# A change to a kernel

A Trainium2 kernel in Tile. Each change is traced through the code before it is run; then its result is given, and at the end why.

## The inputs

From the reference program:

~~~python
D_MODEL = 1024
BATCH = 1
SEQ = 512
DEPTH = 2
N_A_LAYERS = DEPTH // 2
N_B_LAYERS = DEPTH - N_A_LAYERS
Q_BLOCK = 128
NEG_INF = -1e30
NORM_EPS = 1e-6
NSA_HEADS = 16
NSA_GROUPS = 4
NSA_HPG = NSA_HEADS // NSA_GROUPS
NSA_DH = 64
CMP_BLOCK = 32
CMP_STRIDE = 16
CMP_HIDDEN = 256
SLC_BLOCK = 64
SLC_TOP = 16
WINDOW = 512
FORCE_SCORE = 1e4
NSA_IN_WIDTH = NSA_HEADS * NSA_DH + 6 * NSA_GROUPS * NSA_DH + 3 * NSA_HEADS
MLA_HEADS = 8
QK_NOPE = 128
QK_ROPE = 64
MLA_V = 128
Q_LORA = 384
KV_LORA = 256
ROPE_THETA = 10000.0
FFN_HIDDEN = -(-8 * D_MODEL // (3 * 256)) * 256
kernel_name = 'yoco_nsa_mla_hybrid'
_gather_bg = jax.vmap(jax.vmap(lambda src, idx: src[idx]))
~~~

The reference program's inputs, by name, type and shape:

~~~text
x: float32 [1, 512, 1024]
a_attn_norm: float32 [1, 1024]
a_w_in: float32 [1, 1024, 2608]
a_q_norm: float32 [1, 64]
a_kcmp_norm: float32 [1, 64]
a_kslc_norm: float32 [1, 64]
a_kwin_norm: float32 [1, 64]
a_cmp_pos_k: float32 [1, 32, 64]
a_cmp_pos_v: float32 [1, 32, 64]
a_cmp_k_w1: float32 [1, 2048, 256]
a_cmp_k_b1: float32 [1, 256]
a_cmp_k_w2: float32 [1, 256, 64]
a_cmp_v_w1: float32 [1, 2048, 256]
a_cmp_v_b1: float32 [1, 256]
a_cmp_v_w2: float32 [1, 256, 64]
a_w_out: float32 [1, 1024, 1024]
kv_norm: float32 [1024]
kv_w_a: float32 [1024, 320]
kv_c_norm: float32 [256]
kv_w_b: float32 [256, 2048]
kv_k_norm: float32 [192]
b_attn_norm: float32 [1, 1024]
b_w_q_a: float32 [1, 1024, 384]
b_q_a_norm: float32 [1, 384]
b_w_q_b: float32 [1, 384, 1536]
b_q_norm: float32 [1, 192]
b_w_out: float32 [1, 1024, 1024]
ffn_norm: float32 [2, 1024]
ffn_w_gate_up: float32 [2, 1024, 5632]
ffn_w_down: float32 [2, 2816, 1024]
~~~

## The kernel

This version passes the check below. Parts that the changes do not touch are left out, as marked.

~~~python
from contextlib import ExitStack
import numpy as np
import concourse.bass as bass
import concourse.tile as tile
from concourse import mybir
F32 = mybir.dt.float32
F32R = mybir.dt.float32r
AF = mybir.ActivationFunctionType
ALU = mybir.AluOpType
PSUM = bass.MemoryType.PSUM
P = 128
T = 512
NT = T // P
D = 1024
NC = D // P
# ... lines 16 to 18 left out
DH = 64
MH = 8
NOPE = 128
ROPE = 64
QL = 384
KVL = 256
# ... lines 25 to 27 left out
VECS = [("at", 8), ("f0", 8), ("f1", 8), ("kv", 8), ("ba", 8), ("kvc", 2), ("qa", 3), ("kn", 1), ("qn", 1),
# ... lines 29 to 37 left out
NSA_BANKS = {"S": ("x", 4), "acc": ("x", 4), "pt": ("pt", 3), "pv": ("pv", 1)}
# ... lines 39 to 47 left out
    def tile(self, shape, dtype, **kw):
        n = int(np.prod(shape[1:]))
        t = self.pool.tile([shape[0], -(-n // ALIGN) * ALIGN], dtype, **kw)[:, :n]
        if len(shape) == 2:
            return t
        names = "abcdef"[:len(shape) - 1]
        return t.rearrange(f"p ({' '.join(names)}) -> p {' '.join(names)}", **dict(zip(names, shape[1:])))
class Weights:
# ... lines 56 to 64 left out
    def raw(self, w, k0, nk, c0, n, gain=None, eng="dve"):
        ap = w[k0 * P:(k0 + nk) * P, c0:c0 + n].rearrange("(k p) n -> p k n", p=P)
        self.raws.append((ap, nk, n, None if gain is None else gain[:, k0:k0 + nk], eng))
        return len(self.raws) - 1
    def piece(self, key, r, k0, nk, c0, n):
        self.pieces.append((key, r, k0, nk, c0, n))
    def _dma(self):
        ap, nk, n, gain, eng = self.raws[self.n_dma]
        t = self.pool.tile([P, WRAW], F32, tag="wraw", name="wraw", bufs=RAW_BUFS)
        v = t[:, :nk * n].rearrange("p (k n) -> p k n", n=n)
# ... lines 75 to 78 left out
    def _rows(t, nk, n):
        m = -(-n // ALIGN) * ALIGN
        return t[:, :nk * m].rearrange("p (k n) -> p k n", n=m)[:, :, :n]
    def _high(self):
        nc = self.nc
        key, r, k0, nk, c0, n = self.pieces[self.n_high]
        gain = self.raws[r][3]
        while self.n_dma <= r:
            self._dma()
        src = self.raw_tiles[r][:, k0:k0 + nk, c0:c0 + n]
        h = self.pool.tile([P, WCONV], F32R, tag="wh", name="wh", bufs=HIGH_BUFS)
        hv = self._rows(h, nk, n)
        if gain is None:
            nc.scalar.copy(hv, src)
        else:
            for k in range(nk):
                nc.scalar.activation(hv[:, k], src[:, k], AF.Copy, scale=gain[:, k0 + k:k0 + k + 1])
        self.high[self.n_high] = (src, hv)
        self.n_high += 1
    def _low(self):
        nc = self.nc
        key, r, k0, nk, c0, n = self.pieces[self.n_low]
        gain, eng = self.raws[r][3], self.raws[r][4]
        src, hv = self.high.pop(self.n_low)
        l = self.pool.tile([P, WCONV], F32R, tag="wl", name="wl", bufs=LOW_BUFS)
        lv = self._rows(l, nk, n)
        if gain is None:
            e = nc.gpsimd if eng == "pool" else nc.vector
            e.tensor_tensor(lv, src, hv.bitcast(F32), op=ALU.subtract)
        else:
            for k in range(nk):
                nc.vector.scalar_tensor_tensor(lv[:, k], src[:, k], gain[:, k0 + k:k0 + k + 1], hv[:, k].bitcast(F32),
# ... lines 111 to 120 left out
    def look(self, high, low):
# ... lines 122 to 124 left out
        while self.n_low < min(self.n_take + low, self.n_high):
            self._low()
    def take(self, key, high=HIGH_AHEAD, low=LOW_AHEAD):
        i = self.n_take
        assert self.pieces[i][0] == key, (key, self.pieces[i])
        self.look(1 + min(high, 1), 1 + low)
        self.look(1 + high, 1 + low)
# ... lines 132 to 136 left out
def weave(main, fill):
    j = 0
    for i, f in enumerate(main):
        f()
        while j < len(fill) * (i + 1) // len(main):
# ... lines 142 to 145 left out
def in_order(entries):
    out, pos = [], 0
    for lag, f in entries:
        out.append((pos + lag, f))
        if lag == 0:
            pos += 1
    return [f for _, f in sorted(out, key=lambda e: e[0])]
def merge(a, b):
    pos = [(1.0 * (i + 0.5) / len(a), f) for i, f in enumerate(a)]
    pos += [(0.1 + 0.9 * (i + 0.5) / len(b), f) for i, f in enumerate(b)]
    return [f for _, f in sorted(pos, key=lambda e: e[0])]
class Kernel:
    def __init__(self, ctx, tc, a, out):
# ... lines 159 to 163 left out
        self.main = Aligned(ctx.enter_context(tc.tile_pool(name="main", bufs=1)))
        self.wp = Aligned(ctx.enter_context(tc.tile_pool(name="wp", bufs=1)))
        self.W = Weights(tc, self.wp)
# ... lines 167 to 179 left out
    def new_xhl(self, first):
        if first:
            x = self.main.tile([P, NC, T], F32R, tag="xT", name="xH")
            self.xH = [x[:, c] for c in range(NC)]
        else:
            x = [self.main.tile([P, 4, T], F32R, tag="xh" + n, name="xH") for n in "ab"]
            self.xH = [x[c // 4][:, c % 4] for c in range(NC)]
        x = self.main.tile([P, NC, T], F32R, tag="xl", name="xL")
# ... lines 188 to 207 left out
    def consts(self):
        nc, a = self.nc, self.a
        tmp = self.main.tile([P, T], F32, tag="ssq", name="idtmp")[:, :P]
# ... lines 211 to 231 left out
    def more_consts(self):
        nc, a, v = self.nc, self.a, self.v
        self.D0 = self.main.tile([P, T], F32, tag="dist", name="D0")
# ... lines 235 to 237 left out
        nc.scalar.dma_start(self.hs, a["c_hscale"])
        self.gk = []
        for nm in ("ks", "kw", "kc"):
            g = self.cst.tile([P, 1], F32, name="gq" + nm)
            nc.vector.tensor_scalar(g, v[nm], v["q"], -(DH ** -0.5), op0=ALU.mult, op1=ALU.mult)
            self.gk.append(g)
        self.g_qn = self.cst.tile([P, 1], F32, name="g_qn")
        nc.vector.tensor_scalar(self.g_qn, v["qn"], -((NOPE + ROPE) ** -0.5), None, op0=ALU.mult)
    UNITS = {"ksl": (1536, 256, "dve"), "vsl": (1792, 256, "dve"), "kc": (1024, 256, "pool"),
             "vc": (1280, 256, "pool"), "kw": (2048, 256, "dve"), "vwg": (2304, 304, "dve"),
             "q0": (0, 256, "dve"), "q1": (256, 256, "pool"), "q2": (512, 256, "pool"), "q3": (768, 256, "pool")}
    LEAD = ("ksl", "q0", "vwg")
    FILL = ("vsl", "kc", "q1", "w1k", "vc", "kw", "w1v", "q2", "q3")
    def plan(self):
        a, W = self.a, self.W
        w, wo = a["a_w_in"][0], a["a_w_out"][0]
        def kcols(key, w_, K, c0, n, eng="dve", ks=2, gain=None, step=4):
            for k0 in range(0, K, step):
                nk = min(step, K - k0)
                r = W.raw(w_, k0, nk, c0, n, gain, eng)
                for k in range(0, nk, ks):
                    W.piece(key, r, k, min(ks, nk - k), 0, n)
        for u in self.LEAD + self.FILL:
            if u in self.UNITS:
                c0, n, eng = self.UNITS[u]
                for _ in range(2 if u == "vwg" else 1):
                    kcols(u, w, NC, c0, n, eng, step=2 if u in ("ksl", "vwg") else 4)
            else:
                kcols(u, a[f"a_cmp_{u[2:]}_w1"][0], 16, 0, 256, "dve")
        for q in range(2):
            for dd in range(NC // 2):
                if q == 0 or dd > 1:
                    kcols(f"o{q}", wo[512 * q:512 * q + 512], 4, 256 * dd, 256, "pool" if q == 0 else "dve")
                elif dd == 0:
                    rr = [W.raw(wo[512:], 0, 4, 256 * e, 256, None, "dve") for e in range(2)]
                    for k in (0, 2):
                        for r in rr:
                            W.piece("o1", r, k, 2, 0, 256)
        def ffn(layer):
            wg, wd = a["ffn_w_gate_up"][layer], a["ffn_w_down"][layer]
            for jp in range(NFC // 2):
                for up in range(2):
                    kcols(f"gu{layer}", wg, NC, FF * up + 256 * jp, 256)
            for dp in range(D // 256):
# ... lines 282 to 295 stand in the diff
            for k in range(nk):
                W.piece(f"{key}{p}", r, k, 1, 0, n)
# ... lines 298 to 304 stand in the diff
        rr = [W.raw(wbo[512:], 0, 4, 256 * dd, 256, None, "dve") for dd in range(2)]
        for k in (0, 2):
            for r in rr:
                W.piece("bo1", r, k, 2, 0, 256)
        out(1, 2, 4, "dve")
        ffn(1)
    def begin_stage(self, first=False):
        self.new_xhl(first)
        self.ssq = self.main.tile([P, T], F32, name="ssq", tag="ssq")
    def finish_chunk(self, d, tmp, gain=None, tag=("qu", 2)):
        nc = self.nc
        x = self.xT(d)
        self.split(self.xH[d], self.xL[d], x, None if gain is None else gain[:, d:d + 1])
        if d == 0:
            nc.scalar.activation(self.ssq, x, AF.Square)
        else:
            sq = tmp.tile([P, T], F32, tag=tag[0], name="sq", bufs=tag[1])
            nc.scalar.activation(sq, x, AF.Square)
            nc.gpsimd.tensor_tensor(self.ssq, self.ssq, sq, op=ALU.add)
    def diagonals(self, out, ps, cols):
        nc = self.nc
        for c, cs in enumerate(cols):
            nc.vector.tensor_tensor_reduce(out=self.ssq[:, :P], in0=ps[:, cs], in1=self.ident, op0=ALU.mult, op1=ALU.add,
                                           scale=1.0, scalar=0.0, accum_out=out[:, c:c + 1])
    def row_ss(self, ps, tmp):
        nc = self.nc
        ms = tmp.tile([P, NT], F32, tag="ms", name="ms")
        self.mm(ps, self.ones, self.ssq, True, True)
        self.diagonals(ms, ps, [slice(t * P, (t + 1) * P) for t in range(NT)])
        nc.vector.tensor_scalar(ms, ms, 1.0 / D, EPS, op0=ALU.mult, op1=ALU.add)
        r = tmp.tile([P, NT], F32, tag="rcol", name="rcol")
        nc.gpsimd.tensor_tensor(r, ms, self.mhalf[:, :NT], op=ALU.pow)
        return ms, r
    def nsa(self):
        with ExitStack() as ctx:
            sb = self.pool(ctx, "nsa_sb")
            self.ps = self.pool(ctx, "nsa_ps", PSUM)
            self.kn = [sb.tile([P, NT, 256], F32, name=f"kn{br}") for br in range(2)]
            self.V = sb.tile([P, 2, NT, GROUPS, P], F32R, name="V")
            self.sg = sb.tile([P, NT, 48], F32, name="sg")
            self.E = sb.tile([P, NT], F32, name="E")
            self.KcH = sb.tile([P, P], F32R, name="KcH")
            self.KcL = sb.tile([DH, P], F32R, name="KcL")
            self.VC = sb.tile([P, GROUPS, P], F32R, name="VC")
# ... lines 349 to 355 left out
            self.pv = {}
# ... lines 357 to 361 left out
        tag, bufs = NSA_BANKS[kind]
        return self.ps.tile(list(shape), dtype, tag=tag, name=name, bufs=bufs)
    def o_parts(self, sb, g):
        if g not in self.parts:
            if g < SPLIT:
                x = self.main.tile([P, 2, 2, T], F32R, tag="xh" + "ab"[g], name="oHL")
# ... lines 368 to 389 left out
    def keys_feat(self, sb, br, g):
        nc = self.nc
        c = 32 * br
        tr = self.bank("pt", "trk")
        for t in range(NT):
            nc.tensor.transpose(tr[:DH, t * P:(t + 1) * P], self.kn[br][:, t, g * DH:(g + 1) * DH], self.ident)
        kh = sb.tile([P, T + 32], F32R, tag="kh", name="kh", bufs=3)[:, :T + c]
        kl = self.kls[self.n_kl % 3][:, :T + c]
        self.n_kl += 1
        gk = self.gk[br][:DH]
        for o in range(2):
            nc.scalar.activation(kh[64 * o:64 * o + 64, c:], tr[:DH], AF.Copy, scale=gk)
        nc.vector.scalar_tensor_tensor(kl[:DH, c:], tr[:DH], gk, kh[:DH, c:].bitcast(F32),
                                       op0=ALU.mult, op1=ALU.subtract)
        if br:
            nc.scalar.copy(kh[:, :c], self.KcH[:, 32 * g:32 * g + 32].bitcast(F32))
            nc.scalar.copy(kl[:DH, :c], self.KcL[:, 32 * g:32 * g + 32].bitcast(F32))
        self.kts[br, g] = (kh, kl)
    def score_pieces(self, sb, g, i, br):
# ... lines 409 to 412 left out
        st = {"tiles": []}
        def head(h):
# ... lines 415 to 425 left out
            S = []
            for lo, hi in zip(cuts, cuts[1:]):
                S.append(self.bank("S", "S"))
                self.mm(S[-1][:, :hi - lo], q, kh[:, lo:hi], True, False)
                self.mm(S[-1][:, :hi - lo], q, kl[:, lo:hi], False, True)
            sp = self.new_sp()
            m = 3e38
            parts = [(S[0][:, c0:c0 + w], 0, w)] if len(S) == 1 else [(S[0][:, c0:320], 0, 320 - c0),
                                                                    (S[1][:, :c0 + w - 320], 320 - c0, w)]
# ... lines 435 to 439 left out
            if br:
                nc.vector.tensor_tensor_reduce(out=st["c"][:, h], in0=S[0][:, :32], in1=self.Dc[:, i],
# ... lines 442 to 445 left out
            st["tiles"].append(sp)
# ... lines 447 to 454 left out
            sp = st["tiles"][h]
            nc.gpsimd.tensor_scalar(sp[:, :w], sp[:, :w], r, self.sg[:, i, c:c + 1], op0=ALU.mult, op1=ALU.mult)
            self.sps[g, i, br] = st["tiles"]
# ... lines 458 to 474 left out
    def value_pieces(self, sb, g, i, br):
# ... lines 476 to 496 left out
        def low(b):
            pt, ph, pl = st[b]
            nc.vector.tensor_tensor(pl, pt, ph.bitcast(F32), op=ALU.subtract)
        def product(b):
            if b == 0 and first:
                self.pv[g, i] = self.bank("pv", "pv")
            pv = self.pv[g, i]
# ... lines 504 to 507 left out
            if short:
                pv = pv[:DH]
                self.mm(pv, v[:, :DH], ph, start, False)
                self.mm(pv, v[:, DH:], ph, False, False)
                if cmp:
                    self.mm(pv, self.VC[:, g, :DH], st["c"], False, False)
                    self.mm(pv, self.VC[:, g, DH:], st["c"], False, False)
                self.mm(pv, v[:, :DH], pl, False, stop)
            else:
                self.mm(pv, v, ph, start, False)
                if cmp:
                    self.mm(pv, self.VC[:, g], st["c"], False, False)
                self.mm(pv, v, pl, False, stop)
        def halves():
            hi, lo = [self.pv[g, i][r * DH:(r + 1) * DH].rearrange("p (r o q) -> p r o q", o=2, q=P) for r in range(2)]
# ... lines 523 to 554 left out
        for b in range(n + 1):
# ... lines 556 to 559 left out
            if b < n:
                body.append(lambda b=b: low(b))
# ... lines 562 to 564 left out
    def attend(self, steps, score, value, fills):
        prev = None
        tail = []
        for n in range(len(steps) + 1):
            a = score(*steps[n]) if n < len(steps) else []
            body, end = value(*prev) if prev else ([], [])
            weave(merge(a, tail + body), fills[n])
            tail = end
            prev = steps[n] if n < len(steps) else None
        for f in tail + fills[len(steps) + 1]:
            f()
    def nsa_attention(self, sb):
        nc, a, W, bank = self.nc, self.a, self.W, self.bank
# ... lines 578 to 581 left out
        def late_ring():
            if "p" not in late:
                late["p"] = self.main.tile([P, NC, T], F32R, tag="xl", name="pring")
# ... lines 585 to 600 left out
        for c in range(NC):
            xc.append(self.new_sp())
            nc.sync.dma_start(xc[c], x[:, c])
            if c % 2 == 0:
                W.prefetch(c // 2 + 1, min(c // 2 + 1, 2))
            self.split(self.xH[c], self.xL[c], xc[c], self.v["at"][:, c:c + 1])
        self.more_consts()
        for kv in "kv":
            w2[kv] = sb.tile([P, 2, DH], F32, name="w2" + kv, tag="w2")
            nc.sync.dma_start(w2[kv], a[f"a_cmp_{kv}_w2"][0].rearrange("(k p) n -> p k n", p=P))
        blkHL = self.main.tile([P, 2, 2, 4, P], F32R, tag="xha", name="blkHL")
        cbuf = self.main.tile([P, 2048], F32, tag="xhb", name="cbuf")
# ... lines 613 to 645 left out
        def banks(u, b):
            if u == "q0":
                return [bank("S", "acc") for _ in range(2)]
            if u == "vwg" and b == 0:
                return [bank("acc", "acc"), bank("pv", "acc")]
            return [bank("acc", "acc") for _ in range(2)]
        def projection(u):
            st = {}
            def product(k, b, t):
                if k == 0 and b == 0 and t == 0:
                    st["banks"] = banks(u, b)
                if b == 0 and t == 0:
                    st["w"] = W.take(u)
# ... lines 659 to 668 left out
            def vwg_product(k, b, t):
                if k == 0 and t == 0:
                    st["banks"] = banks(u, b)
                if t == 0:
                    st["w"] = W.take(u)
# ... lines 674 to 696 left out
            def q_high(b, o):
                src, hi, _ = q_parts(b)[o]
                nc.scalar.copy(hi, src)
            def q_parts(b):
                g0 = 4 * int(u[1])
                qs = self.qs[:, g0:g0 + 4, 256 * b:256 * b + 256].rearrange("p (a o) q -> p a o q", o=2)
                tr = st["tr", b].rearrange("p a t q -> p a (t q)")
                return [(tr[DH * o:DH * o + DH], qs[:DH, :, o], qs[DH:, :, o]) for o in range(2)]
            def q_low(b):
                for src, hi, lo in q_parts(b):
# ... lines 707 to 717 left out
            if u in ("ksl", "kw"):
# ... lines 719 to 726 left out
                if br:
                    out.append((8, keys(1, 0)))
# ... lines 729 to 734 left out
            else:
# ... lines 736 to 738 left out
                if u == "q1":
                    out.append((9.5, keys(0, 1)))
            return out
        def compression(kv):
            st = {}
            def blocks(gg):
                if gg == 0:
                    st["b1"] = sb.tile([P, 256], F32, tag="b1", name="b1")
                    nc.scalar.dma_start(st["b1"], a["l_rows"][:, 256 * (kv == "v"):256 * (kv == "v") + 256])
# ... lines 748 to 753 left out
            def prepare(k):
                pos = self.v["pos_" + kv][:, 4 * k:4 * k + 4].unsqueeze(2).to_broadcast([P, 4, 31])
# ... lines 756 to 761 left out
            def product(k, j):
                if k == 0 and j == 0:
                    st["acc"] = bank("acc", "accm")
                wh, wl = W.take("w1" + kv)
                for kk in range(2):
                    m = 4 * k + 2 * j + kk
                    self.mm3(st["acc"][:, :256], blkHL[:, k % 2, 0, m % 4], blkHL[:, k % 2, 1, m % 4],
                             wh[:, kk], wl[:, kk], m == 0, m == 15)
            def gelu_a():
                zu = sb.tile([P, 2, 256], F32, tag="qu", name="zu", bufs=2)
                st["z"], st["u"] = z, u = zu[:, 0], zu[:, 1]
                nc.vector.tensor_tensor(z, st["acc"][:, :256], st["b1"], op=ALU.add)
# ... lines 774 to 784 left out
            def hidden():
                tr = bank("acc", "trh")
# ... lines 787 to 791 left out
            def k_out():
                st["o"] = o = bank("acc", "cmpo")
                for k in range(2):
                    self.mm(o[:, :DH], st["hT"][:, k], w2[kv][:, k], k == 0, k == 1)
# ... lines 796 to 803 left out
            def k_feat():
                tr = bank("acc", "trkc")
# ... lines 806 to 809 left out
            def v_out():
                o = bank("acc", "cmpo")
                for g in range(GROUPS):
                    for k in range(2):
                        self.mm(o[:32, g * DH:(g + 1) * DH], st["hT"][:, k, g * 32:(g + 1) * 32], w2[kv][:, k],
# ... lines 815 to 827 left out
            if kv == "k":
                return out + [(4.1, k_out), (5.1, k_factor), (6.1, k_scaled), (7.1, k_feat)]
            return out + [(4.1, v_out)]
        def work(units, extra=()):
            out = sum([compression(u[2:]) if u in ("w1k", "w1v") else projection(u) for u in units], [])
            return in_order(out + list(extra))
        keys = lambda br, g: (lambda: self.keys_feat(sb, br, g))
        def residual():
            late["on"] = True
            self.res = self.main.tile([P, NC, T], F32, tag="xT", name="xT")
# ... lines 838 to 842 left out
        for f in work(self.LEAD, [(-8, keys(0, 0))]):
# ... lines 844 to 846 left out
        fills = [[] for _ in range(len(steps) + 2)]
        fill = work(self.FILL)
        n0 = 0
        for n, at in enumerate(CUTS):
            k = len(fill) * at // CUTS[-1]
            fills[n] += fill[n0:k]
            n0 = k
        fills[RES_STEP].append(residual)
# ... lines 855 to 857 left out
        for (br, g), n in first.items():
            if n > 8:
                fills[n - 2].append(keys(br, g))
        o0, o1 = OUT_STEPS
        for j in range(NC * 4):
            fills[o0 + (o1 - o0) * j // (NC * 4)].append(lambda j=j: o_piece(0, j))
        fills[o0][:0] = [lambda: None] * 4
        self.attend(steps, lambda *s: self.score_pieces(sb, *s), lambda *s: self.value_pieces(sb, *s), fills)
# ... lines 866 to 870 left out
    def out_piece(self, key, d, k, nk, oh, ol, bank, pc):
        nc, W = self.nc, self.W
        if d % 2 == 0 and k % 2 == 0:
            pc[k, d // 2] = W.take(key)
        if k == 0:
            pc["acc", d] = bank("acc", "oacc")
        wh, wl = pc[k - k % 2, d // 2]
        cs = slice((d % 2) * P, (d % 2) * P + P)
        self.mm3(pc["acc", d], wh[:, k % 2, cs], wl[:, k % 2, cs], oh[k], ol[k], k == 0, k == nk - 1)
        if k == nk - 1:
            nc.vector.tensor_tensor(self.xT(d), pc.pop(("acc", d)), self.xT(d), op=ALU.add)
    def ffn(self, layer):
        nc, W = self.nc, self.W
        last = layer == 1
        with ExitStack() as ctx:
# ... lines 886 to 890 left out
            key = f"gu{layer}"
            acc = None
# ... lines 893 to 899 left out
            for jp in range(NFC // 2):
                acc = [[ps.tile([P, T], F32, tag="acc", name="acc", bufs=6) for _ in range(2)] for _ in range(2)]
                for up in range(2):
                    for pc in range(4):
                        wh, wl = W.take(key)
                        for j in range(2):
                            cs = slice(j * P, (j + 1) * P)
                            for k in range(2):
                                c = 2 * pc + k
                                self.mm3(acc[up][j], wh[:, k, cs], wl[:, k, cs], self.xH[c], self.xL[c],
# ... lines 910 to 912 left out
                for j in range(2):
# ... lines 914 to 916 left out
                    nc.vector.tensor_tensor(tg, acc[0][j], rB, op=ALU.mult)
                    nc.scalar.activation(tg, tg, AF.Silu)
                    nc.vector.tensor_tensor(tu, acc[1][j], rB, op=ALU.mult)
                    nc.vector.tensor_tensor(tu, tu, tg, op=ALU.mult)
                    self.split(hH[:, f], hL[:, f], tu)
            key = f"dn{layer}"
            if not last:
                self.begin_stage()
            for dp in range(NC // 2):
                acc = [ps.tile([P, T], F32, tag="acc", name="dacc", bufs=6) for _ in range(2)]
                for pc in range(NFC // 2):
                    wh, wl = W.take(key)
                    for j in range(2):
                        cs = slice(j * P, (j + 1) * P)
                        for k in range(2):
                            c = 2 * pc + k
                            self.mm3(acc[j], wh[:, k, cs], wl[:, k, cs], hH[:, c], hL[:, c], c == 0, c == NFC - 1)
                for j in range(2):
                    d = 2 * dp + j
                    if not last:
                        nc.vector.tensor_tensor(self.xT(d), acc[j], self.xT(d), op=ALU.add)
                        self.finish_chunk(d, sb)
                    else:
                        o = sb.tile([P, T], F32, tag="oo", name="oo", bufs=2)
                        nc.vector.tensor_tensor(o, acc[j], self.xT(d), op=ALU.add)
# ... lines 942 to 948 left out
    def mla_tables(self, sb):
        nc, a = self.nc, self.a
        self.M0 = self.main.tile([P, T], F32, tag="dist", name="M0")
        nc.scalar.dma_start(self.M0, a["c_mask"])
        cos = sb.tile([P, NT, ROPE], F32, tag="spB", name="cos", bufs=4)
        sin = sb.tile([P, NT, ROPE], F32, tag="spB", name="sin", bufs=4)
# ... lines 955 to 957 left out
        gpe = sb.tile([P, 2 * ROPE], F32, tag="spB", name="gpe", bufs=4)
        nc.scalar.dma_start(gpe, a["l_rows"][:, 512:])
        for j, nm in enumerate("kq"):
            gb = gpe[:, j * ROPE:(j + 1) * ROPE]
            gbb = gb.unsqueeze(1).to_broadcast([P, NT, ROPE])
            c = sb.tile([P, NT, ROPE], F32, name="tc" + nm)
            s = sb.tile([P, NT, ROPE], F32, name="ts" + nm)
# ... lines 965 to 967 left out
    def rope(self, sb, dst, src, nm, t, n):
        nc = self.nc
        tc_, ts_ = self.rope_t[nm]
        A = sb.tile([P, 2, ROPE], F32, tag="ra", name="ra", bufs=1)[:, :n]
        B = sb.tile([P, 2, ROPE], F32, tag="rb", name="rb", bufs=1)[:, :n]
        nc.vector.tensor_tensor(A, src, tc_[:, t].unsqueeze(1).to_broadcast([P, n, ROPE]), op=ALU.mult)
        nc.vector.tensor_tensor(B, src, ts_[:, t].unsqueeze(1).to_broadcast([P, n, ROPE]), op=ALU.mult)
        nc.gpsimd.tensor_tensor(dst[:, :, :32], A[:, :, :32], B[:, :, 32:], op=ALU.subtract)
        nc.gpsimd.tensor_tensor(dst[:, :, 32:], A[:, :, 32:], B[:, :, :32], op=ALU.add)
    def mla_attn(self, sb, ps):
        nc, W = self.nc, self.W
        BANKS = {"S": 2, "pt": 2, "pv": 1, "acc": 3}
# ... lines 980 to 983 left out
        kpe = sb.tile([P, NT, ROPE], F32, name="kpe")
        pess = sb.tile([P, NT], F32, name="pess")
        e = sb.tile([P, NT], F32, name="erow")
        low = {}
        def row_scales():
            ms, low["r"] = self.row_ss(bank("pt", "ssp"), sb)
            nc.vector.tensor_scalar(e, ms, EPS, None, op0=ALU.mult)
        def down(key, n, width, tags, parts, gain, lag):
            st = {"u": {}}
            def product(c, t):
                if c == 0:
                    st[t] = bank(tags[t], "acc")
                if t == 0:
                    st["w"] = W.take(key)
                wh, wl = st["w"]
                self.mm3(st[t][:, :width], self.xH[c][:, tok(t)], self.xL[c][:, tok(t)], wh[:, 0], wl[:, 0],
                         c == 0, c == NC - 1)
            def copied(t):
                if t == 0:
                    st["ss"] = sb.tile([P, NT], F32, tag="lss", name="lss", bufs=2)
                st["u"][t] = u = sb.tile([P, T], F32, tag="spA", name="lu", bufs=4)
                nc.scalar.copy(u[:, :width], st[t][:, :width])
            def squares(t):
                junk = sb.tile([P, T], F32R, tag="ph", name="lsq", bufs=2)
                nc.scalar.activation(junk[:, :n], st["u"][t][:, :n], AF.Square, accum_out=st["ss"][:, t:t + 1])
            def factors():
                nc.vector.scalar_tensor_tensor(st["ss"], st["ss"], 1.0 / n, e, op0=ALU.mult, op1=ALU.add)
                nc.gpsimd.tensor_tensor(st["ss"], st["ss"], self.mhalf[:, :NT], op=ALU.pow)
            def scaled(t):
                u = st["u"][t]
                nc.vector.tensor_scalar(u[:, :n], u[:, :n], st["ss"][:, t:t + 1], None, op0=ALU.mult)
            def feat(c):
                st["tr"] = tr = bank("pt", "trl")
                for t in range(NT):
                    nc.tensor.transpose(tr[:, tok(t)], st["u"][t][:, c * P:(c + 1) * P], self.ident)
                nc.scalar.activation(parts()[0][:, c], tr, AF.Copy, scale=gain[:, c:c + 1])
            def feat_low(c):
                h, l = parts()
                nc.vector.scalar_tensor_tensor(l[:, c], st["tr"], gain[:, c:c + 1], h[:, c].bitcast(F32),
                                               op0=ALU.mult, op1=ALU.subtract)
            def rope_key(t):
                pe = sb.tile([P, ROPE], F32, tag="pe", name="pe", bufs=2)
                nc.vector.tensor_scalar(pe, st["u"][t][:, KVL:KVL + ROPE], low["r"][:, t:t + 1], None, op0=ALU.mult)
                sq = sb.tile([P, ROPE], F32, tag="pesq", name="pesq", bufs=2)
                nc.scalar.activation(sq, pe, AF.Square, accum_out=pess[:, t:t + 1])
                self.rope(sb, kpe[:, t].unsqueeze(1), pe.unsqueeze(1), "k", t, 1)
            def key_squares():
                nc.vector.tensor_scalar(pess, pess, 1.0 / (NOPE + ROPE), EPS, op0=ALU.mult, op1=ALU.add)
            out = []
            for c in range(NC):
                for t in range(NT):
# ... lines 1035 to 1041 stand in the diff
            for c in range(n // P):
                out += [(lag + 1 + 1 * c, lambda c=c: feat(c)), (lag + 2 + 1 * c, lambda c=c: feat_low(c))]
# ... lines 1044 to 1055 stand in the diff
        pc = {}
        def tokens(part):
            if "tok" not in low:
                low["tok"] = self.main.tile([P, NC * T], F32, tag="xl", name="tok_buf")
            tb = low["tok"]
            if part == "kn":
                return tb[:, 0:1024].rearrange("p (t h d) -> p t h d", t=NT, h=2)
            if part == "qn":
                return tb[:, 1024:2048].rearrange("p (t h d) -> p t h d", t=NT, h=2)
            if part == "kp":
                return tb[:, 2048:3072].rearrange("p (t h r d) -> p t h r d", t=NT, h=2, r=2)
            return tb[:, 3072:3584].rearrange("p (t h d) -> p t h d", t=NT, h=2)
        def keys(p):
            st = {"w": []}
            def product(t, k):
                if t == 0:
                    st["w"].append(W.take(f"kb{p}"))
                    if k == 0:
                        V[p] = [sb.tile([P, 2, NT, P], F32R, tag="V" + x, name="V" + x, bufs=2) for x in "HL"]
# ... lines 1075 to 1080 stand in the diff
            def squares(t):
                st["ss", t] = ss = sb.tile([P, 2], F32, tag="mss", name="mss", bufs=4)
                for h in range(2):
                    nc.scalar.activation(tokens("kn")[:, t, h], view(t)[:, h, 0], AF.Square, accum_out=ss[:, h:h + 1])
                nc.scalar.copy(V[p][0][:, :, t], view(t)[:, :, 1])
            def factors(t):
                ss = st["ss", t]
                nc.vector.tensor_scalar(ss, ss, 1.0 / (NOPE + ROPE), pess[:, t:t + 1], op0=ALU.mult, op1=ALU.add)
                nc.gpsimd.tensor_tensor(ss, ss, self.mhalf[:, :2], op=ALU.pow)
                nc.vector.tensor_tensor(V[p][1][:, :, t], view(t)[:, :, 1], V[p][0][:, :, t].bitcast(F32), op=ALU.subtract)
            def scaled(t):
                ss = st["ss", t]
                nc.vector.tensor_tensor(tokens("kn")[:, t], view(t)[:, :, 0],
                                        ss.unsqueeze(2).to_broadcast([P, 2, NOPE]), op=ALU.mult)
                for h in range(2):
                    nc.gpsimd.tensor_scalar(tokens("kp")[:, t, h], kpe[:, t].unsqueeze(1).to_broadcast([P, 2, ROPE]),
                                            ss[:, h:h + 1], 1.0, op0=ALU.mult, op1=ALU.mult)
            out = []
            for t in range(NT):
                out += [(0, lambda t=t, k=k: product(t, k)) for k in range(2)]
                out += [(-0.9, lambda t=t: squares(t)), (0.2, lambda t=t: factors(t)), (0.5, lambda t=t: scaled(t))]
# ... lines 1102 to 1108 stand in the diff
                if k == 0:
                    st[t] = bank("acc", "qacc")
                wh, wl = st["w"][k]
                self.mm3(st[t][:, :384], qaH[:, k, tok(t)], qaL[:, k, tok(t)], wh[:, 0], wl[:, 0], k == 0, k == 2)
                if t == NT - 1:
                    W.look(min(k, 1), 1 if k else 0)
            def view(t):
                return st[t][:, :384].rearrange("p (h d) -> p h d", h=2)
            def squares(t):
                st["ss", t] = ss = sb.tile([P, 2], F32, tag="mss", name="mssq", bufs=4)
                junk = tokens("qn")[:, t].rearrange("p h d -> p (h d)")[:, :NOPE + ROPE]
                for h in range(2):
                    nc.scalar.activation(junk, view(t)[:, h], AF.Square, accum_out=ss[:, h:h + 1])
            def factors(t):
                self.rsqrt(st["ss", t], st["ss", t], NOPE + ROPE)
            def scaled(t):
                ss = st["ss", t]
                st["u", t] = u = sb.tile([P, 2, ROPE], F32, tag="qpu", name="qpu", bufs=2)
                nc.vector.tensor_tensor(tokens("qn")[:, t], view(t)[:, :, :NOPE],
                                        ss.unsqueeze(2).to_broadcast([P, 2, NOPE]), op=ALU.mult)
                nc.vector.tensor_tensor(u, view(t)[:, :, NOPE:], ss.unsqueeze(2).to_broadcast([P, 2, ROPE]), op=ALU.mult)
            def rotated(t):
                self.rope(sb, tokens("qp")[:, t], st["u", t], "q", t, 2)
            out = []
            for t in range(NT):
                out += [(0, lambda t=t, k=k: product(t, k)) for k in range(3)]
                out += [(-0.9, lambda t=t: squares(t)), (0.2, lambda t=t: factors(t)), (3.3, lambda t=t: scaled(t)),
                        (4.3, lambda t=t: rotated(t))]
            return out
        def feature_major(part, h):
            p, d = h // 2, hd[h]
            st = {}
            def turned():
                st["tr"] = tr = bank("pt", "tr" + part)
                for t in range(NT):
                    src = tokens(part)[:, t]
                    src = src.rearrange("p h d -> p (h d)") if part == "qp" else src[:, h % 2]
                    nc.tensor.transpose(tr[:, tok(t)], src.rearrange("p r d -> p (r d)") if part == "kp" else src, self.ident)
                sc = -((NOPE + ROPE) ** -0.5)
                if part == "qp":
                    for o in range(2):
                        hd[2 * p + o]["qp"] = q = sb.tile([P, T], F32R, tag="qp", name="qp", bufs=3)
                        s = slice(64 * o, 64 * o + 64)
                        nc.scalar.activation(q[s], tr[s], AF.Copy, scale=sc)
                    return
                for x in "HL":
# ... lines 1155 to 1159 left out
            def low_part():
                tr = st["tr"]
                sc = -((NOPE + ROPE) ** -0.5)
# ... lines 1163 to 1173 left out
        def keys_feat(h):
            return feature_major("kn", h) + feature_major("kp", h)
        def queries_feat(p):
            return feature_major("qn", 2 * p) + feature_major("qn", 2 * p + 1) + feature_major("qp", 2 * p)
        sps = {}
        def score_pieces(h):
            st = {}
            def block(n):
                d, i = hd[h], QORDER[n]
                w = P * (i + 1)
                nk = max(256, w)
                S = bank("S", "S")
                So = S[:, :nk]
                self.mm(So, d["qnH"][:, tok(i)], d["knH"][:, :nk], True, False)
                self.mm(So, d["qnH"][:, tok(i)], d["knL"][:, :nk], False, False)
                self.mm(So, d["qnL"][:, tok(i)], d["knH"][:, :nk], False, False)
                self.mm(So, d["qp"][:, tok(i)], d["kpH"][:, :nk], False, False)
                self.mm(So, d["qp"][:, tok(i)], d["kpL"][:, :nk], False, True)
# ... lines 1192 to 1194 left out
                nc.vector.tensor_tensor_reduce(out=sp[:, :w], in0=S[:, :w], in1=self.M0[:, T - w:], op0=ALU.add,
# ... lines 1196 to 1209 left out
            nc.vector.tensor_scalar(x[:, :P], self.ident, 0.0, None, op0=ALU.mult)
        def value_pieces(h):
            st = {}
            def transposed(b):
                pt = bank("pt", "pt")
                for i in range(b, NT):
                    nc.tensor.transpose(pt[:, tok(i)], sps[h, i][:, tok(b)], self.ident)
                c = b * P
                if b == NT - 1:
                    st[b] = pt[:, c:], edge[0][:, P:], edge[1][:, P:], edge
                else:
                    ph, pl = [sb.tile([P, T], F32R, tag="p" + x, name="p" + x, bufs=2) for x in "hl"]
                    st[b] = pt[:, c:], ph[:, c:], pl[:, c:], (ph[:, c:], pl[:, c:])
                nc.scalar.copy(st[b][1], st[b][0])
            def low_part(b):
                src, ph, pl, _ = st[b]
                nc.vector.tensor_tensor(pl, src, ph.bitcast(F32), op=ALU.subtract)
            def product(b):
                if b == 0:
                    st["pv"] = bank("pv", "pv")
                ph, pl = st[b][3]
                VH, VL = [v[:, h % 2, b] for v in V[h // 2]]
                o = st["pv"][:, min(b * P, T - 256):]
                self.mm(o, VH, ph, b == 0, False)
                self.mm(o, VL, ph, False, False)
                self.mm(o, VH, pl, False, b == NT - 1)
            def high_out():
                if h % 2 == 0:
                    oT[h // 2] = [sb.tile([P, 2, T], F32R, tag="mo" + x, name="mo" + x, bufs=3) for x in "hl"]
                nc.scalar.copy(oT[h // 2][0][:, h % 2], st["pv"])
            def low_out():
                oh, ol = oT[h // 2]
                nc.vector.tensor_tensor(ol[:, h % 2], st["pv"], oh[:, h % 2].bitcast(F32), op=ALU.subtract)
            body = [lambda: transposed(0)]
            for b in range(NT):
                if b + 1 < NT:
                    body.append(lambda b=b: (low_part(b), transposed(b + 1)))
                else:
                    body.append(lambda b=b: low_part(b))
                body.append(lambda b=b: product(b))
            return body, [high_out, low_out]
        def o_piece(q, j):
            oh, ol = [[oT[2 * q + k // 2][x][:, k % 2] for k in range(4)] for x in range(2)]
# ... lines 1253 to 1266 stand in the diff
        fills[4] = in_order(queries(3))
        fills[5] = in_order(keys(3) + queries_feat(3) + keys_feat(6) + keys_feat(7) + o_pieces(0, 8))
        fills[6] = in_order(o_pieces(8, 18))
        fills[7] = in_order(o_pieces(18, 30))
        fills[8] = in_order(o_pieces(30, 32))
        self.attend([(h,) for h in range(MH)], score_pieces, value_pieces, fills)
        self.begin_stage()
        for j in MLA_OUT_ORDER:
            o_piece(1, j)
            if j % 4 == 3:
                self.finish_chunk(j // 4, sb, self.v["f1"], tag=("spA", 4))
def yoco_kernel(tc, a, out):
    with ExitStack() as ctx:
        Kernel(ctx, tc, a, out).run()
def shape_constants():
    f = np.float32
    p = np.arange(P)[:, None]
    u = np.arange(T)[None, :] - (T - P)
    dist = np.where(u <= p, (p - u).astype(f), f(BIG)).astype(f)
    mask = np.where(u <= p, f(0), f(BIG)).astype(f)
    j = np.arange(32)[None, None, :]
    t = (np.arange(NT)[None, :, None] * P + p[:, :, None])
    ok = (16 * j + 31 <= t) & (j < 31)
    cdist = np.where(ok, (t - 16 * j).astype(f) - f(15.5), f(BIG)).astype(f)
    inv = (f(10000.0) ** (-np.arange(0, ROPE, 2, dtype=f) / f(ROPE))).astype(f)
    ang = (np.arange(T, dtype=f)[:, None] * inv[None, :]).astype(f)
    def rows(v):
        return np.concatenate([v, v], axis=1).reshape(NT, P, ROPE).swapaxes(0, 1)
    return {"c_dist": dist, "c_mask": mask, "c_cdist": cdist,
            "c_hscale": np.broadcast_to(np.tile((2.0 ** (-(np.arange(HEADS) + 1.0))).astype(f).reshape(GROUPS, 1, 4),
                                                (1, 2, 1)).reshape(1, GROUPS, 8), (P, GROUPS, 8)),
            "c_cos": rows(np.cos(ang).astype(f)), "c_sin": rows(np.sin(ang).astype(f))}
def layouts(a):
    def cols(v):
        return np.asarray(v).reshape(-1, P).T
    def dup(v):
        return np.concatenate([np.asarray(v)] * 2).reshape(P, 1)
    src = {
        "at": cols(a["a_attn_norm"][0]), "f0": cols(a["ffn_norm"][0]), "f1": cols(a["ffn_norm"][1]),
        "kv": cols(a["kv_norm"]), "ba": cols(a["b_attn_norm"][0]), "kvc": cols(a["kv_c_norm"]),
        "qa": cols(a["b_q_a_norm"][0]), "kn": cols(a["kv_k_norm"][:NOPE]), "qn": cols(a["b_q_norm"][0][:NOPE]),
        "q": dup(a["a_q_norm"][0]), "ks": dup(a["a_kslc_norm"][0]), "kw": dup(a["a_kwin_norm"][0]),
        "kc": dup(a["a_kcmp_norm"][0]), "rowok": (np.arange(P)[:, None] >= 31).astype(np.float32),
# ... lines 1310 to 1336 left out
~~~

## The check

Each version is built for the chip and then run in the instruction-level simulator with its race detector on. The run must end, and the outputs must be finite and agree with the reference within bounds. A version can fail by a data race, a semaphore race, a deadlock, NaN or inf, wrong values, a read of memory that it has not written, or a refusal by the build. The simulator fills memory that was never written with NaN and refuses most reads of bytes that still belong to an earlier tile. Tile gives a tile its slot at its first write; tiles of one tag take their slots in the order in which the code first writes them, while other ready work may be reordered; a deadlock over slots is found when the kernel is built. The race detector takes semaphore waits and drains, with what follows from them, as order. Queue order serves between TensorE's matmuls and transposes, except in the row-tile case below; on another engine it does not order a compute instruction's write after an earlier compute instruction's read, whatever the distance. It also counts as data races, when nothing orders them, two engines on one PSUM bank and 32-partition quadrant, reads included; two matmuls from different row tiles of one tiling mode into one bank and quadrant; and two Pool instructions in which different Q7 cores both read or both write the same 16 partitions, the cores being counted from each operand's start partition. A wait on an engine's compute instruction covers its earlier compute instructions. Most reads of SBUF or PSUM bytes last written under another tensor's name are refused, padding included.

## Change 1, to the kernel above

~~~diff
--- before.py
+++ after.py
@@ -282,14 +282,11 @@
                 kcols(f"dn{layer}", wd, NFC, 256 * dp, 256)
         ffn(0)
         wka, wqa = a["kv_w_a"], a["b_w_q_a"][0]
-        for k0, nk in ((0, 3), (3, 3), (6, 2)):
-            r = W.raw(wka, k0, nk, 0, KVL + ROPE, self.v["kv"], "dve")
-            for k in range(nk):
-                W.piece("kva", r, k, 1, 0, KVL + ROPE)
-        for k0, nk in ((0, 3), (3, 3), (6, 2)):
-            r = W.raw(wqa, k0, nk, 0, QL, self.v["ba"], "dve")
-            for k in range(nk):
-                W.piece("qa", r, k, 1, 0, QL)
+        for key, w_, n, gain in (("qa", wqa, QL, self.v["ba"]), ("kva", wka, KVL + ROPE, self.v["kv"])):
+            for k0, nk in ((0, 3), (3, 3), (6, 2)):
+                r = W.raw(w_, k0, nk, 0, n, gain, "dve")
+                for k in range(nk):
+                    W.piece(key, r, k, 1, 0, n)
         wkb, wqb, wbo = a["kv_w_b"], a["b_w_q_b"][0], a["b_w_out"][0]
         def up(key, w_, nk, n, p, eng):
             r = W.raw(w_, 0, nk, n * p, n, None, eng)
@@ -298,7 +295,7 @@
         def out(q, d0, d1, eng):
             for dd in range(d0, d1):
                 kcols(f"bo{q}", wbo[512 * q:512 * q + 512], 4, 256 * dd, 256, eng)
-        for key, p in (("kb", 0), ("qb", 0), ("kb", 1), ("qb", 1), ("qb", 2), ("kb", 2), ("qb", 3)):
+        for key, p in (("qb", 0), ("kb", 0), ("qb", 1), ("kb", 1), ("qb", 2), ("kb", 2), ("qb", 3)):
             up(key, *((wkb, 2, 512) if key == "kb" else (wqb, 3, 384)), p, "dve")
         up("kb", wkb, 2, 512, 3, "pool")
         out(0, 0, 4, "dve")
@@ -1035,7 +1032,7 @@
                     out.append((0, lambda c=c, t=t: product(c, t)))
                     if c == NC - 1:
                         out.append((-0.9, lambda t=t: copied(t)))
-                if c == 0 and key == "kva":
+                if c == 0 and key == "qa":
                     out.append((6, row_scales))
             out += [(t / 4 - 0.3, lambda t=t: squares(t)) for t in range(NT)] + [(1, factors)]
             out += [(lag + t / 10, lambda t=t: scaled(t)) for t in range(NT)]
@@ -1044,12 +1041,11 @@
             if width > n:
                 out += [(4 + 3 * t, lambda t=t: rope_key(t)) for t in range(NT)] + [(18, key_squares)]
             return out
-        ckH = sb.tile([P, 2, T], F32R, name="ckH")
-        ckL = sb.tile([P, 2, T], F32R, name="ckL")
-        def q_parts():
-            if "qa" not in low:
-                low["qa"] = [self.main.tile([P, 3, T], F32R, tag="xh" + x, name="qa") for x in "ab"]
-            return low["qa"]
+        qa = [sb.tile([P, 3, T], F32R, name="qa" + x) for x in "HL"]
+        def ck_parts():
+            if "ck" not in low:
+                low["ck"] = [self.main.tile([P, 2, T], F32R, tag="xh" + x, name="ck") for x in "ab"]
+            return low["ck"]
         hd = {h: {} for h in range(MH)}
         V = {}
         oT = {}
@@ -1075,6 +1071,7 @@
                 if k == 0:
                     st[t] = bank("acc", "kacc")
                 wh, wl = st["w"][k]
+                ckH, ckL = ck_parts()
                 self.mm3(st[t], ckH[:, k, tok(t)], ckL[:, k, tok(t)], wh[:, 0], wl[:, 0], k == 0, k == 1)
             def view(t):
                 return st[t].rearrange("p (h s d) -> p h s d", h=2, s=2)
@@ -1102,7 +1099,7 @@
             return out
         def queries(p):
             st = {"w": []}
-            qaH, qaL = q_parts()
+            qaH, qaL = qa
             def product(t, k):
                 if t == 0:
                     st["w"].append(W.take(f"qb{p}", *((1, 0) if k == 2 else ())))
@@ -1253,14 +1250,14 @@
             self.out_piece(f"bo{q}", j // 4, j % 4, 4, oh, ol, lambda _, name: bank("S" if q and j // 4 in MLA_S_CHUNKS else "acc", name), pc)
         def o_pieces(a, b):
             return [(0, lambda j=j: o_piece(0, j)) for j in range(a, b)]
-        lead = down("kva", KVL, KVL + ROPE, ("acc", "acc", "acc", "pv"), lambda: (ckH, ckL), self.v["kvc"], 8)
-        lead += down("qa", QL, QL, ("S", "S", "acc", "acc"), q_parts, self.v["qa"], 4)
+        lead = down("qa", QL, QL, ("acc", "acc", "acc", "pv"), lambda: qa, self.v["qa"], 8)
+        lead += down("kva", KVL, KVL + ROPE, ("S", "S", "acc", "acc"), ck_parts, self.v["kvc"], 4)
+        q1 = queries(1)
+        lead += queries(0) + keys(0) + queries_feat(0) + q1[:14] + keys_feat(0) + keys_feat(1) + keys(1)
         for f in in_order(lead):
             f()
-        for f in in_order(keys(0) + queries(0) + keys_feat(0) + keys_feat(1) + queries_feat(0) + keys(1)):
-            f()
         fills = [[] for _ in range(MH + 2)]
-        fills[0] = in_order(keys_feat(2) + queries(1))
+        fills[0] = in_order(q1[14:] + keys_feat(2))
         both = in_order(queries_feat(1) + queries(2) + keys_feat(3))
         fills[1], fills[2] = both[:len(both) // 2 + 8], both[len(both) // 2 + 8:]
         fills[3] = in_order(keys(2) + queries_feat(2) + keys_feat(4) + keys_feat(5))
~~~

### Trace

1. The diff, hunk by hunk.
 - Plan: the pieces are now qa (8), then kva (8).
 - Plan: the order after that is qb0, kb0, qb1, kb1, qb2, kb2, qb3. Tags wraw, wh, wl.
 - `row_scales` moves to the qa pass.
 - `qa` becomes two `[P,3,T]` tiles of `sb`. `ck` becomes two `[P,2,T]` tiles on tags xha/xhb.
 - `keys.product` fetches `ck_parts()`. `queries` reads `qa`.
 - The lead becomes one `in_order` list, with `q1[:14]` in it and `q1[14:]` in `fills[0]`. Banks: qa on acc×3 + pv, kva on S×2 + acc×2.

2. Does the take order match the plan, given the assert in `take`? Zero-lag entries keep list order. Takes run qa×8, kva×8, qb0×3, kb0×2, then qb1×3 (each at t == 0, and `q1[:14]` holds t = 0 and 1 at seven entries each), then kb1×2. `q1[14:]` has only t = 2 and 3, which take nothing. Later qb2, kb2, qb3 and kb3 follow the plan. The keys match, so the assert holds.

3. Are xha/xhb free for ck? `feat` of kva first writes ck after all 64 down products, which are the readers of `self.xH` there. The ck size of 2·512·4 = 4096 bytes is below the 8192 of `[P,4,T]`. The last reader of ck is keys(3) in `fills[5]`, ahead of `begin_stage`. ck is written at positions 69 to 71 (64 + 4 + 1 + c, then one more) and first read at 76 by keys(0). Every byte it reads has a writer under that name.

4. qa is written at 32 + 8 + 1 + c = 41, 42, 43 and low one later; queries(0) reads from 64. `e` comes from `row_scales` at about position 10, before `factors` at 33. `low["r"]` is there long before `rope_key`. This part is in order. The `sb` pool grows from 8 KiB to 12 KiB per partition; its total cannot be formed from the printed lines.

5. Positions of the rope key entries. After kva the position is 64. `rope_key(t)` stands at 68, 71, 74, 77, and `key_squares` at 64 + 18 = 82. queries(0) has 4·3 = 12 zero-lag products, 64 to 75. keys(0) has products at 76 and 77 for t = 0, after which `factors(0)` stands at 78.2. Then `factors(1)` is at 80.2, `factors(2)` at 82.2, `factors(3)` at 84.2.

6. Is `pess` ready at 78.2? `factors` reads `pess[:, t:t + 1]` as an addend expected to be `pess/(NOPE+ROPE) + EPS`, which `key_squares` makes in place at 82. So t = 0 and t = 1 are emitted before it and read the raw sum of 64 squares, 192 times too large. Tile keeps traced order for that read and later overwrite. The keys of tokens 0 to 255 in heads 0 and 1 get a far too small factor. Formerly `key_squares` stood at 32 + 18 = 50, inside the 32 qa products and before any `keys`. This is a certain numeric fault if the kernel builds and runs.

7. Which weight tiles are held by the split? Call qb1's pieces i, i+1, i+2. `product(t, k)` reads `st["w"][k]` for t up to 3. The readers for t = 2 and 3 are now emitted in `fills[0]`, after keys(1), whose products take i+3 and i+4. So five wh and five wl tiles must live at once: i..i+2 until `q1[14:]`, and i+3, i+4 for kb1.

8. Can kb1 finish without qb1's slots? kb1's t = 0 sum needs `wh, wl = st["w"][1]`, piece i+4. With at most four `wl` slots, i+4 needs the slot of i+3, which keys(1) itself reads up to kacc 3, or one of i to i+2, released only when the qb1 product of t = 3 has read it. That product writes a `qacc` bank of tag acc. Bank tiles of one tag are first written in code order: kacc 0 to 3, then qacc 2 and 3. `BANKS` gives acc three slots, so kacc 3 needs one of kacc 0, 1 and 2 released, and kacc 1 and 2 wait for piece i+4 as kacc 0 does. The chain closes: wl i+4 → qacc 3 → kacc 3 → kacc 0 → wl i+4. Reordering ready work cannot break it, since nothing in it becomes ready.

9. Does the code have five slots? `HIGH_BUFS` and `LOW_BUFS` stand in left-out lines and the diff does not alter them. The printed lines bear on them. For k == 2 `queries` passes `take(..., 1, 0)`, limiting the lows to i..i+2 and the highs to i..i+3. `W.look(min(k, 1), 1 if k else 0)` produces low i+3 only at t == NT - 1, after pieces i and i+1 have been used. Such throttling serves a purpose when three lows and four highs fill, or nearly fill, the tags. With five free lows it would have little. In the earlier code no take occurred while three pieces were held: fills[0] ran `keys_feat(2) + queries(1)` with no other take. Other users hold one piece or two. The constants are inferred rather than seen.

10. Remaining places. `tokens("qn")` is rewritten by q1 squares after queries_feat(0) in list order, the same succession as `queries_feat(1) + queries(2)`; the lags inside `feature_major` are left out. The kn region is reused by keys(1) after keys_feat(0) and (1). `mss` has four slots and each user finishes within 3.3 positions. Nothing closes a cycle there. The new ck operands are F32R SBUF tiles for TensorE, written by ScalarE and VectorE, which is legal.

11. Weighing. Two faults stand. The early read of `pess` in step 6 follows from printed numbers alone and gives finite wrong values. The slot cycle of steps 7 to 9 is met earlier, when the kernel is built, and depends on the weight tags having fewer than five slots, which the throttling strongly suggests. The build is forecast to find a slot deadlock between kb1's weight pieces and the delayed `q1[14:]` products; should there be slots enough, wrong values follow instead.

Verdict before the run: it deadlocks (chance of passing: 4 in 100).

### Result

The version deadlocked.

~~~text
DeadlockException: Deadlock detected!
Tile wh_8064 (needed by I-8065, InstTensorCopy from kernel.py::92) is waiting for a slot of tag 'wh' (without tag= or offset=, a tile's tag is its name) of pool 'wp' (bufs=4); all of that tag's slots are held by wh_7862, wh_7973, wh_7985, wh_7992.
Tile wraw_8620 (needed by I-8621, InstDMACopy from kernel.py::75) is waiting for a slot of tag 'wraw' (without tag= or offset=, a tile's tag is its name) of pool 'wp' (bufs=3); all of that tag's slots are held by wraw_7977, wraw_8070, wraw_8336.
Tile wl_8066 (needed by I-8067, InstTensorTensor from kernel.py::107) is waiting for a slot of tag 'wl' (without tag= or offset=, a tile's tag is its name) of pool 'wp' (bufs=3); all of that tag's slots are held by wl_7864, wl_7975, wl_7987.
Tile kacc_8130 (needed by I-8131, InstMatmult from kernel.py::190) is waiting for a slot of tag 'acc' of pool 'mla_ps' (bufs=3); all of that tag's slots are held by kacc_8074, kacc_8096, kacc_8113.
If the tiles on a line above must be live at the same time, raise bufs= for their tag or give some of them another tag.
  line 1330, in kernel: with tile.TileContext(nc, schedule_with_timeline_sim=True) as tc:
~~~

## Trying a fix

Steps 7 to 9 hold: `wl` has three slots, all held, `wl_8066` waits, and `kacc_8130` waits on three `acc` banks. The repair must emit every qb1 product before keys(1) takes weights. Step 6's `key_squares` at 82, after `factors(0)` at 78.2, needs an earlier place too.

~~~diff
--- before.py
+++ after.py
@@ -1040,5 +1040,5 @@
                 out += [(lag + 1 + 1 * c, lambda c=c: feat(c)), (lag + 2 + 1 * c, lambda c=c: feat_low(c))]
             if width > n:
-                out += [(4 + 3 * t, lambda t=t: rope_key(t)) for t in range(NT)] + [(18, key_squares)]
+                out += [(4 + 3 * t, lambda t=t: rope_key(t)) for t in range(NT)] + [(13.5, key_squares)]
             return out
         qa = [sb.tile([P, 3, T], F32R, name="qa" + x) for x in "HL"]
@@ -1253,10 +1253,9 @@
         lead = down("qa", QL, QL, ("acc", "acc", "acc", "pv"), lambda: qa, self.v["qa"], 8)
         lead += down("kva", KVL, KVL + ROPE, ("S", "S", "acc", "acc"), ck_parts, self.v["kvc"], 4)
-        q1 = queries(1)
-        lead += queries(0) + keys(0) + queries_feat(0) + q1[:14] + keys_feat(0) + keys_feat(1) + keys(1)
+        lead += queries(0) + keys(0) + queries_feat(0) + queries(1) + keys_feat(0) + keys_feat(1) + keys(1)
         for f in in_order(lead):
             f()
         fills = [[] for _ in range(MH + 2)]
-        fills[0] = in_order(q1[14:] + keys_feat(2))
+        fills[0] = in_order(keys_feat(2))
         both = in_order(queries_feat(1) + queries(2) + keys_feat(3))
         fills[1], fills[2] = both[:len(both) // 2 + 8], both[len(both) // 2 + 8:]
~~~

All twelve qb1 products now precede the kb1 takes, so the weight slots can free in the planned order. `key_squares` stands at 77.5, after `rope_key(3)` at 77 and before `factors(0)` at 78.2. The risks left are the lags inside `feature_major`, where q1 rewrites the qn tokens, and the 4 KiB growth of `sb`, whose total is not printed. The first looks tolerable, since `queries_feat(1) + queries(2)` already has the same succession. Chance of passing: 85 in 100.

The patched version passed the check.

The run confirms the three edits together, on the simulator only, not on a chip. They cure the slot cycle for the check; the `key_squares` move was not tested alone. Given up is the split that left half of `queries(1)` to `fills[0]`. "The repair must emit every qb1 product before keys(1) takes weights" is too strong: putting `keys(1)` and its plan entry ahead of qb1 would break the cycle too, though untried.

## Why change 1 failed

By the stated Tile behaviour, tiles of a tag are first written in code order; a slot frees only after its tile's last access, for these weight and bank tiles a read. Before the change `queries(1)` was whole, with no other take inside it, so its own products freed its weights. The second fault's rule is that Tile keeps the traced order of a read and a later in-place update; formerly the update of `pess` was traced before every `keys`.

On a chip. The build stops while the instructions are being ordered, so no program exists and nothing reaches a chip.

The trace in hindsight. The forecast was right. Steps 7 and 8 decided it; the weight slot counts in step 9 were a guess from `take(..., 1, 0)` and `W.look`, which the message settles: `wl` 3, `wh` 4. The three `acc` slots were already printed in `BANKS`. With three lows, kb1's first piece i+3 already waits, one earlier than the chain's `wl i+4`.

Step 4 is loose in "The `sb` pool grows from 8 KiB to 12 KiB per partition": those are the sizes of the ck pair and the qa pair, and the pool holds many other tiles.

Step 10 is false in "each user finishes within 3.3 positions": `squares` at -0.9 to `scaled` at 3.3 spans 4.2. Its order for `kn` rests on left-out lags, and "Other users hold one piece or two" in step 9 partly on the unseen `MLA_OUT_ORDER`.

The second fault, steps 5 and 6, recounts correctly, but no run showed its wrong values, because the build stopped first. In the patched version `key_squares` stands at 77.5, half a position after `rope_key(3)` and 0.7 before `factors(0)`. The first gap is fixed, since both lags count from 64. One zero-lag entry fewer between the kva pass and `factors(0)` would put `factors(0)` at 77.2, ahead of `key_squares`, and bring the fault back; one more would do no harm.

To carry over. When a list of lagged work is cut and its tail moved behind another stage, list the weight tiles the tail still reads, add those the stage between takes, and compare with the tag's slots, following the shared PSUM tag's order as well. When stages are swapped, recompute absolute positions of lagged in-place updates against their first reader.
